# Layer-1 residual stream moved to DRAM tiles, its SBUF slots shared with the scan scratch and the split outputs, and the decay buffers regrouped

A Trainium2 kernel in Tile, reviewed for correctness before it was run.

## The reference

~~~python
import math
import jax
import jax.numpy as jnp
from jax import lax
import numpy as np
D_MODEL = 1024
BATCH = 1
SEQ = 128
DEPTH = 2
DEC_BATCH = 1
DEC_SEQ = 512
PAST_LEN = 128
GRID_W = 64
N_MIXERS = 2
N_CONV_LAYERS = (DEPTH + 1) // 2
N_SSD_LAYERS = DEPTH // 2
CONV_WIDTH = 2 * D_MODEL
CONV_K = 31
SSD_INNER = 2 * D_MODEL
SSD_HEAD_DIM = 64
SSD_HEADS = SSD_INNER // SSD_HEAD_DIM
SSD_GROUPS = 4
D_STATE = 128
SSD_CONV_K = 5
CHUNK = 128
XBC_DIM = SSD_INNER + 2 * SSD_GROUPS * D_STATE
SSD_PROJ_DIM = SSD_INNER + XBC_DIM + 2 * SSD_HEADS
EPS = 1e-6
kernel_name = 'conv_ssd_hybrid_diffusion_step'
def rms_norm(x, g):
    xf = x.astype(jnp.float32)
    y = xf * lax.rsqrt(jnp.mean(xf * xf, axis=-1, keepdims=True) + EPS)
    return (y * g.astype(jnp.float32)).astype(x.dtype)
def layer_norm(x, g, b):
    xf = x.astype(jnp.float32)
    mu = jnp.mean(xf, axis=-1, keepdims=True)
    xc = xf - mu
    var = jnp.mean(xc * xc, axis=-1, keepdims=True)
    y = xc * lax.rsqrt(var + EPS) * g.astype(jnp.float32) + b.astype(jnp.float32)
    return y.astype(x.dtype)
def depthwise_conv(x, w, b):
    k = w.shape[0]
    y = lax.conv_general_dilated(x, w[:, None, :], window_strides=(1,), padding=[(k // 2, k // 2)],
                                 dimension_numbers=('NWC', 'WIO', 'NWC'), feature_group_count=x.shape[-1])
    return y + b
def adaln_params(cond, w, b):
    m = jax.nn.silu(cond) @ w + b
    return jnp.split(m, 3, axis=-1)
def conformer_branch(h, on_grid, w_in, b_in, w_dw, b_dw, ln_g, ln_b, w_out):
    u = h @ w_in + b_in
    a, a_gate, z = jnp.split(u, 3, axis=-1)
    v = a * jax.nn.sigmoid(a_gate)
    nb, length, e = v.shape
    if on_grid:
        rows = length // GRID_W
        v = v.reshape(nb * rows, GRID_W, e)
    v = depthwise_conv(v, w_dw, b_dw).reshape(nb, length, e)
    v = jax.nn.silu(layer_norm(v, ln_g, ln_b))
    return (v * jax.nn.silu(z)) @ w_out
def ssd_scan(x, dt, a_neg, bm, cm, h0):
    f32 = jnp.float32
    b, l, nh, p = x.shape
    g, n = bm.shape[2], bm.shape[3]
    r = nh // g
    c = l // CHUNK
    xdt = (x.astype(f32) * dt[..., None]).reshape(b, c, CHUNK, g, r, p)
    la = jnp.moveaxis((dt * a_neg).reshape(b, c, CHUNK, g, r), 2, -1)
    a_cum = jnp.cumsum(la, axis=-1)
    bc = bm.astype(f32).reshape(b, c, CHUNK, g, n)
    cc = cm.astype(f32).reshape(b, c, CHUNK, g, n)
    lower = jnp.tril(jnp.ones((CHUNK, CHUNK), dtype=bool))
    seg = a_cum[..., :, None] - a_cum[..., None, :]
    decay_mat = jnp.exp(jnp.where(lower, seg, -jnp.inf))
    cb = jnp.einsum('bclgn,bcsgn->bcgls', cc, bc)
    y_diag = jnp.einsum('bcgrls,bcsgrp->bclgrp', cb[:, :, :, None] * decay_mat, xdt)
    decay_to_end = jnp.exp(a_cum[..., -1:] - a_cum)
    chunk_states = jnp.einsum('bcsgn,bcgrs,bcsgrp->bcgrpn', bc, decay_to_end, xdt)
    chunk_decay = jnp.exp(a_cum[..., -1])
    def step(state, inp):
        dec, st = inp
        return state * dec[..., None, None] + st, state
    h0g = h0.astype(f32).reshape(b, g, r, p, n)
    final, prev = lax.scan(step, h0g, (jnp.moveaxis(chunk_decay, 1, 0), jnp.moveaxis(chunk_states, 1, 0)))
    prev = jnp.moveaxis(prev, 0, 1)
    y_off = jnp.einsum('bclgn,bcgrpn,bcgrl->bclgrp', cc, prev, jnp.exp(a_cum))
    y = (y_diag + y_off).reshape(b, l, nh, p)
    return y, final.reshape(b, nh, p, n)
def ssd_branch(h, h0_f, h0_b, w_in, w_conv, b_conv, dt_bias_f, dt_bias_b, a_log_f, a_log_b, d_skip, norm_g, w_out):
    f32 = jnp.float32
    b, l, _ = h.shape
    u = h @ w_in
    z, xbc, dt_raw = jnp.split(u, [SSD_INNER, SSD_INNER + XBC_DIM], axis=-1)
    xbc = jax.nn.silu(depthwise_conv(xbc, w_conv, b_conv))
    xs, bm, cm = jnp.split(xbc, [SSD_INNER, SSD_INNER + SSD_GROUPS * D_STATE], axis=-1)
    xs = xs.reshape(b, l, SSD_HEADS, SSD_HEAD_DIM)
    bm = bm.reshape(b, l, SSD_GROUPS, D_STATE)
    cm = cm.reshape(b, l, SSD_GROUPS, D_STATE)
    dtr_f, dtr_b = jnp.split(dt_raw.astype(f32), 2, axis=-1)
    dt_f = jax.nn.softplus(dtr_f + dt_bias_f.astype(f32))
    dt_b = jax.nn.softplus(dtr_b + dt_bias_b.astype(f32))
    a_f = -jnp.exp(a_log_f.astype(f32))
    a_b = -jnp.exp(a_log_b.astype(f32))
    y_f, s_f = ssd_scan(xs, dt_f, a_f, bm, cm, h0_f)
    flip = lambda t: jnp.flip(t, axis=1)
    y_b, s_b = ssd_scan(flip(xs), flip(dt_b), a_b, flip(bm), flip(cm), h0_b)
    y = y_f + flip(y_b) + d_skip.astype(f32)[:, None] * xs.astype(f32)
    y = y.reshape(b, l, SSD_INNER) * jax.nn.silu(z.astype(f32))
    y = rms_norm(y.reshape(b, l, SSD_GROUPS, SSD_INNER // SSD_GROUPS),
                 norm_g.reshape(SSD_GROUPS, SSD_INNER // SSD_GROUPS)).reshape(b, l, SSD_INNER)
    return y.astype(h.dtype) @ w_out, s_f, s_b
def setup_inputs(seed: int = 0) -> dict:
    key = jax.random.key(seed)
    ks = jax.random.split(key, 32)
    f32 = jnp.float32
    nc, ns = N_CONV_LAYERS, N_SSD_LAYERS
    def nrm(k, shape, s):
        return jax.random.normal(k, shape, f32) * s
    def dt_bias(k):
        dt = jnp.exp(jax.random.uniform(k, (ns, SSD_HEADS), f32, math.log(1e-3), math.log(1e-1)))
        return dt + jnp.log(-jnp.expm1(-dt))
    state_shape = (DEC_BATCH, ns, SSD_HEADS, SSD_HEAD_DIM, D_STATE)
    return {
        'x_prompt': nrm(ks[0], (BATCH, SEQ, D_MODEL), 1.0),
        'x_sample': nrm(ks[1], (DEC_BATCH, DEC_SEQ, D_MODEL), 1.0),
        'state_fwd': nrm(ks[2], state_shape, 0.5),
        'state_bwd': nrm(ks[3], state_shape, 0.5),
        'c': nrm(ks[4], (DEC_BATCH, D_MODEL), 1.0),
        'c_ctx': nrm(ks[5], (D_MODEL,), 1.0),
        'ada_w': nrm(ks[6], (DEPTH, D_MODEL, 3 * D_MODEL), 0.5 * D_MODEL ** -0.5),
        'ada_b': nrm(ks[7], (DEPTH, 3 * D_MODEL), 0.02),
        'norm_g': 1.0 + nrm(ks[8], (DEPTH, D_MODEL), 0.1),
        'conv_w_in': nrm(ks[9], (nc, D_MODEL, 3 * CONV_WIDTH), D_MODEL ** -0.5),
        'conv_b_in': nrm(ks[10], (nc, 3 * CONV_WIDTH), 0.02),
        'conv_w_dw': nrm(ks[11], (nc, CONV_K, CONV_WIDTH), CONV_K ** -0.5),
        'conv_b_dw': nrm(ks[12], (nc, CONV_WIDTH), 0.02),
        'conv_ln_g': 1.0 + nrm(ks[13], (nc, CONV_WIDTH), 0.1),
        'conv_ln_b': nrm(ks[14], (nc, CONV_WIDTH), 0.02),
        'conv_w_out': nrm(ks[15], (nc, CONV_WIDTH, D_MODEL), CONV_WIDTH ** -0.5),
        'ssd_w_in': nrm(ks[16], (ns, D_MODEL, SSD_PROJ_DIM), D_MODEL ** -0.5),
        'ssd_w_conv': nrm(ks[17], (ns, SSD_CONV_K, XBC_DIM), SSD_CONV_K ** -0.5),
        'ssd_b_conv': nrm(ks[18], (ns, XBC_DIM), 0.02),
        'ssd_dt_bias_f': dt_bias(ks[19]),
        'ssd_dt_bias_b': dt_bias(ks[20]),
        'ssd_a_log_f': jnp.log(jax.random.uniform(ks[21], (ns, SSD_HEADS), f32, 1.0, 16.0)),
        'ssd_a_log_b': jnp.log(jax.random.uniform(ks[22], (ns, SSD_HEADS), f32, 1.0, 16.0)),
        'ssd_d': 1.0 + nrm(ks[23], (ns, SSD_HEADS), 0.1),
        'ssd_norm_g': 1.0 + nrm(ks[24], (ns, SSD_INNER), 0.1),
        'ssd_w_out': nrm(ks[25], (ns, SSD_INNER, D_MODEL), SSD_INNER ** -0.5),
        'final_norm_g': 1.0 + nrm(ks[26], (D_MODEL,), 0.1),
    }
def reference(x_prompt, x_sample, state_fwd, state_bwd, c, c_ctx, ada_w, ada_b, norm_g,
              conv_w_in, conv_b_in, conv_w_dw, conv_b_dw, conv_ln_g, conv_ln_b, conv_w_out,
              ssd_w_in, ssd_w_conv, ssd_b_conv, ssd_dt_bias_f, ssd_dt_bias_b, ssd_a_log_f, ssd_a_log_b,
              ssd_d, ssd_norm_g, ssd_w_out, final_norm_g):
    yp = x_prompt
    ys = x_sample
    cond_ctx = c_ctx[None, None, :]
    cond_lat = c[:, None, :]
    new_f = []
    new_b = []
    for i in range(DEPTH):
        j = i // N_MIXERS
        sh_p, sc_p, gt_p = adaln_params(cond_ctx, ada_w[i], ada_b[i])
        sh_s, sc_s, gt_s = adaln_params(cond_lat, ada_w[i], ada_b[i])
        hp = rms_norm(yp, norm_g[i]) * (1.0 + sc_p) + sh_p
        hs = rms_norm(ys, norm_g[i]) * (1.0 + sc_s) + sh_s
        if i % N_MIXERS == 0:
            cw = (conv_w_in[j], conv_b_in[j], conv_w_dw[j], conv_b_dw[j], conv_ln_g[j], conv_ln_b[j], conv_w_out[j])
            out_p = conformer_branch(hp, False, *cw)
            out_s = conformer_branch(hs, True, *cw)
        else:
            sw = (ssd_w_in[j], ssd_w_conv[j], ssd_b_conv[j], ssd_dt_bias_f[j], ssd_dt_bias_b[j],
                  ssd_a_log_f[j], ssd_a_log_b[j], ssd_d[j], ssd_norm_g[j], ssd_w_out[j])
            zero_state = jnp.zeros((yp.shape[0], SSD_HEADS, SSD_HEAD_DIM, D_STATE), jnp.float32)
            out_p, s_f, s_b = ssd_branch(hp, zero_state, zero_state, *sw)
            out_s, _, _ = ssd_branch(hs, state_fwd[:, j], state_bwd[:, j], *sw)
            new_f.append(s_f)
            new_b.append(s_b)
        yp = yp + gt_p * out_p
        ys = ys + gt_s * out_s
    y_prompt = rms_norm(yp, final_norm_g)
    y_sample = rms_norm(ys, final_norm_g)
    new_state_fwd = jnp.stack(new_f, axis=1).astype(x_prompt.dtype)
    new_state_bwd = jnp.stack(new_b, axis=1).astype(x_prompt.dtype)
    return (y_prompt, y_sample, new_state_fwd, new_state_bwd)
_drawn_inputs = setup_inputs
def setup_inputs(seed=0):
    import zlib
    import numpy as np
    out = dict(_drawn_inputs(seed))
    spreads = {}
    factors = {'conv_b_in': 8.0, 'conv_b_dw': 6.715, 'conv_ln_b': 8.0, 'ssd_d': 5.682}
    for name, (base, spread) in spreads.items():
        noise = np.random.default_rng([zlib.crc32(name.encode()), seed]).standard_normal(out[name].shape)
        drawn = base * np.exp(spread * noise) if base else spread * noise
        out[name] = jnp.asarray(drawn.astype(out[name].dtype))
    for name, factor in factors.items():
        out[name] = (out[name] * factor).astype(out[name].dtype)
    return out
~~~

## The kernel before

This version passed the check below.

Parts that the change does not touch are left out, as marked.

~~~python
from contextlib import ExitStack
import concourse.bass as bass
import concourse.tile as tile
from concourse import mybir
from concourse._compat import with_exitstack
F32 = mybir.dt.float32
F32R = mybir.dt.float32r
I32 = mybir.dt.int32
AF = mybir.ActivationFunctionType
ALU = mybir.AluOpType
P = 128
NT = 640
NP = 128
HN = 320
KD = 8
EPS = 1e-6
CK = 31
NH = 32
NG = 4
PW = 642
_C = {}
_n = 0
# ... lines 23 to 28 left out
NCST = _n
# ... lines 30 to 34 left out
def trunk(ctx: ExitStack, tc: tile.TileContext, a: dict):
    nc = tc.nc
    PSUM = bass.MemoryType.PSUM
    gp = ctx.enter_context(tc.tile_pool(name="gp", bufs=1))
    dr = ctx.enter_context(tc.tile_pool(name="dr", bufs=1, space=bass.MemoryType.DRAM))
    V, S, G, T = nc.vector, nc.scalar, nc.gpsimd, nc.tensor
    cst = gp.tile([P, NCST], F32, name="cst")
    nc.sync.dma_start(out=cst, in_=a["cst"][:, 0:NCST])
    cst0 = []
    def c(name, i=0, n=1):
# ... lines 45 to 47 left out
        return cst[:, o : o + n]
    eye = c("eye", 0, 128)
    ones = gp.tile([P, P], F32, name="ones")
    V.memset(ones, 1.0)
    junk = gp.tile([P, 1], F32, name="junk1")
    epsb = gp.tile([P, 1], F32, name="epsb")
    V.memset(epsb, EPS)
    x = []
    for k in range(KD):
        x.append(gp.tile([P, NT], F32, name=f"x{k}"))
    def split_w(src, n, sub, pool=gp, bufs=(2, 3, 3)):
        wf = pool.tile([P, 1024], F32, tag="wf", bufs=bufs[0], name="wf")
        nc.sync.dma_start(out=wf[:, :n], in_=src)
        wh = pool.tile([P, 1024], F32R, tag="wh", bufs=bufs[1], name="wh")
        S.copy(out=wh[:, :n], in_=wf[:, :n])
        wl = pool.tile([P, 1024], F32R, tag="wl", bufs=bufs[2], name="wl")
        sub.tensor_sub(out=wl[:, :n], in0=wf[:, :n], in1=wh[:, :n].bitcast(F32))
        return wh, wl
    ap_ctx = ctx.enter_context(ExitStack())
    ap = ap_ctx.enter_context(tc.tile_pool(name="ap", bufs=1))
    scz = ap.tile([P, KD, 32], F32, name="scz")
# ... lines 69 to 71 left out
    mod = [gp.tile([P, 12, 2, 2], F32, name=f"mod{l}") for l in range(2)]
# ... lines 73 to 76 left out
    def ada_load(l, b, wtile, nk):
        ws = []
        for k0 in range(0, KD, nk):
            w = wtile("wa")
            nc.sync.dma_start(out=w[:, 0 : nk * 256], in_=a["w_ada"][12 * l + b, :, k0 * 256 : (k0 + nk) * 256])
            ws += [w[:, k * 256 : k * 256 + 256] for k in range(nk)]
        return l, b, ws
    def ada_products(ws, ps):
# ... lines 85 to 87 left out
        row = ap.tile([P, 256], F32, tag="ada_row", bufs=2, name="ada_row")
# ... lines 89 to 93 left out
    def ada_bias(l, b, ps, act=False):
        if act:
            for j in range(2):
                S.activation(out=mod[l][:, b, j], in_=ps[:, 2 * j : 2 * j + 2], func=AF.Identity, bias=c("ada_b", 24 * l + 2 * b + j))
        else:
            V.tensor_tensor(out=mod[l][:, b], in0=ps.rearrange("p (j c) -> p j c", c=2), in1=c("ada_b", 24 * l + 2 * b, 2).unsqueeze(2).broadcast_to([P, 2, 2]), op=ALU.add)
    def ada_block(l, b, ws, ps):
        ada_turn(ada_products(ws, ps), ps[:, 256:260])
        ada_bias(l, b, ps[:, 256:260])
    gsc = [gp.tile([P, KD, 2], F32, name=f"gsc{l}") for l in range(2)]
    def ada_scale(l, k):
        S.activation(out=gsc[l][:, k, :], in_=mod[l][:, k, 1], func=AF.Identity, scale=c(f"ng{l}", k), bias=c(f"ng{l}", k))
    EVEN = ((0, HN, 0), (HN, NT, 0))
    ODD = ((0, 384, 0), (384, NT, 128))
# ... lines 108 to 112 left out
    def dense_all(ps, wh, wl, tiles, wofs, banks=EVEN):
        nk = len(tiles)
        for b, (t0, t1, at) in enumerate(banks):
            for k, (hi, lo) in enumerate(tiles):
                ws, wls = wh[:, wofs[k] : wofs[k] + 128], wl[:, wofs[k] : wofs[k] + 128]
                for n, (w, t) in enumerate(((ws, hi), (ws, lo), (wls, hi))):
                    T.matmul(ps[:, b, at : at + t1 - t0], lhsT=w, rhs=t[:, t0:t1], start=k == 0 and n == 0, stop=k == nk - 1 and n == 2)
    SEGS = ((0, slice(0, 64)), (1, slice(64, HN)))
    def halves(t):
        return t.rearrange("p (b n) -> p b n", b=2)
    def gated_residual(l, m, ps):
        for cd, sl in SEGS:
            xv = halves(x[m])[:, :, sl]
            V.scalar_tensor_tensor(out=xv, in0=ps[:, :, sl], scalar=gain(l, m, cd), in1=xv, op0=ALU.mult, op1=ALU.add)
    FIVE = tuple((ch * 128, 128) for ch in range(5))
    def column_sums(ps, tiles, parts=FIVE):
        for i, (t0, nt) in enumerate(parts):
            for n, t in enumerate(tiles):
                last = T.matmul(ps[0:nt, i : i + 1], lhsT=t[:, t0 : t0 + nt], rhs=ones[:, 0:1], start=n == 0, stop=n == len(tiles) - 1)
        return last
    def spread(ps, col, parts=FIVE):
        for i, (t0, nt) in enumerate(parts):
            last = T.matmul(ps[:, t0 : t0 + nt], lhsT=col[0:nt, i : i + 1].broadcast_to([nt, P]), rhs=eye[0:nt, 0:nt], start=True, stop=True)
        return ps[:, 0 : parts[-1][0] + parts[-1][1]], last
    QN = 160
# ... lines 138 to 149 left out
    def hbuf(name, dt=F32R):
        return gp.tile([P, NT], dt, tag="hT", bufs=16, name=name)
    def modulate(l, k, t, o, sub=V, act=False):
        hi, lo = hbuf("h_hi"), hbuf("h_lo")
        for cd, sl in SEGS:
            tv = halves(t)[:, :, sl]
            ov, hv = (halves(z)[:, :, sl] if l == 0 else halves(z[:, 0:NP] if cd == 0 else z[:, NP:NT]) for z in (o, hi))
            sc, sh = gsc[l][:, k, cd : cd + 1], shift(l, k, cd)
            S.activation(out=hv, in_=tv, func=AF.Identity, scale=sc, bias=sh)
            if act:
                S.activation(out=ov, in_=tv, func=AF.Identity, scale=sc, bias=sh)
            else:
                V.tensor_scalar(out=ov, in0=tv, scalar1=sc, scalar2=sh, op0=ALU.mult, op1=ALU.add)
        sub.tensor_sub(out=lo, in0=o, in1=hi.bitcast(F32))
        return hi, lo
    def keep_order(begun):
        prev = {}
        for ins in nc.cur_bb.bb.instructions[begun:]:
            e = str(ins.engine)
            if e in prev:
                tc.add_manual_dep(ins, prev[e], mybir.DependencyInfo(mybir.DependencyClass.NoSync, mybir.DependencyReason.DATA), reason="order")
# ... lines 171 to 174 left out
    pp = ctx.enter_context(tc.tile_pool(name="l0ps", bufs=1, space=PSUM))
    def mm(name):
        return pp.tile([P, 2, 512], F32, tag="mm", bufs=2, name=name)
    tm_ctx = ctx.enter_context(ExitStack())
    tmp = tm_ctx.enter_context(tc.tile_pool(name="tm", bufs=1))
    cst0.append(tmp.tile([P, NCST0], F32, name="cst0"))
    px_ctx = ExitStack()
    px = px_ctx.enter_context(tc.tile_pool(name="xps", bufs=1, space=PSUM))
    with tc.tile_pool(name="sp", bufs=1) as sp, tc.tile_pool(name="sps", bufs=1, space=PSUM) as sps:
        def stt(name):
            return sp.tile([P, NT], F32, tag="st", bufs=11, name=name)
        def wat(name):
            return sp.tile([P, 1024], F32, tag="wa", bufs=12, name=name)
        def ada(k):
            ada_block(*ada_load(0, k, wat, 4), sps.tile([P, 512], F32, tag="ada", bufs=2, name="ada"))
            ada_scale(0, k)
        def product(k, xr):
            h.append(modulate(0, k, xr[k], stt("modo"), V, k % 2 == 1))
            for (g, ps), (wh, wl) in zip(first, wfirst):
                dense(ps, wh, wl, k * 128, *h[k], k == 0, k == 7)
        for k in range(KD):
            nc.sync.dma_start(out=x[k], in_=a["x"][:, k, :])
        rps = px.tile([P, 2, 512], F32, tag="x", bufs=1, name="rps")
        with tc.high_priority(offset=1000):
            for k in range(KD):
                sq = stt("rms_sq")
                S.activation(out=sq, in_=x[k], func=AF.Square)
                quarter_sums(rps[:, 0, 320:480], sq, k == 0, k == KD - 1)
            pr0 = quarter_spread(rps, quarter_rstd(rps[:, 0, 320:480], 1024, lambda name: sp.tile([P, QN], F32, name=name)))
            rs0 = stt("rs0")
            S.copy(out=halves(rs0), in_=pr0)
        S.activation(out=junk, in_=rs0[:, 0:1], func=AF.Sigmoid)
        wfirst = []
        for k, (g, where) in enumerate(((16, {}), (0, {}), (17, dict(pool=sp, bufs=(1, 1, 1))))):
            ada(k)
            wfirst.append(split_w(a["w_in1"][g], 1024, G, **where))
        first = [(16, mm("u16_")), (0, mm("u0_")), (17, px.tile([P, 2, 512], F32, tag="x", bufs=1, name="u17_"))]
        nc.sync.dma_start(out=cst0[0], in_=a["cst"][:, NCST : NCST + NCST0])
        xr = []
        for k in range(KD):
            if k < 5:
                ada(k + 3)
            xr.append(stt("xr"))
            V.tensor_mul(out=halves(xr[k]), in0=halves(x[k]), in1=halves(rs0) if k else pr0)
            product(k, xr)
    with tc.tile_pool(name="l0", bufs=1) as lp:
        def cs(name, dt=F32):
            return lp.tile([P, NT], dt, tag="cs", bufs=32, name=name)
        ssum = lp.tile([P, 2, QN], F32, name="ssum")
        LAG = 10
        Z_AT = {5: (0,), 10: (1,), 13: (2,), 14: (3, 4), 15: (5, 6)}
        Z_END = list(range(7, 16))
# ... lines 227 to 230 left out
        def z_more(n):
            for _ in range(min(n, len(Z_END))):
                z_tile(Z_END.pop(0))
        ahead = []
# ... lines 235 to 245 left out
        for i in range(3):
            t = lp.tile([P, 2, 30], F32, name=f"eb{i}")
            G.memset(t, 0.0)
            eb.append(t)
        def sigmoid(i, psg):
            sg = tmp.tile([P, NT], F32, tag="tm", bufs=2, name="sg")
            S.activation(out=halves(sg), in_=psg[:, :, 0:HN], func=AF.Sigmoid, bias=c("b_in", 16 + i))
            return sg
        def gate(i, sg, psa):
            v = tmp.tile([P, NT], F32, tag="v", bufs=4, name="v")
# ... lines 256 to 261 left out
        def conv(items, npool, final=False):
            order = sorted((t for t in range(CK) if t != 15), key=lambda t: -abs(t - 15))
            late, taps = order[:npool], order[npool:]
            accs = [cvp.tile([P, 1024], F32, tag="cva", bufs=2, name="cva")[:, 0:NT] for _ in items]
# ... lines 266 to 274 left out
            for (i, v), acc in zip(items, accs):
# ... lines 276 to 285 left out
                pr = lp.tile([P, 2, 15, 15], F32, tag="pr", bufs=1, name="seam")
# ... lines 287 to 292 left out
                for tap in late:
                    d = tap - 15
                    lo, hi = max(0, -d), min(64, 64 - d)
                    tp = lp.tile([P, 10, 52], F32, tag="tp", bufs=3, name="tp")
# ... lines 297 to 306 left out
        def ln_sums(i, ps):
            sq = tmp.tile([P, NT], F32, tag="tm", bufs=2, name="sq")
# ... lines 309 to 352 left out
        cvp = pa_ctx.enter_context(tc.tile_pool(name="cvps", bufs=1, space=PSUM))
# ... lines 354 to 378 left out
        pst = cvp.tile([P, 1024], F32, tag="cva", bufs=2, name="pst").rearrange("p (a n) -> p a n", a=2)
        for i in range(LAG, 16):
            sq = tmp.tile([P, NT], F32, tag="tm", bufs=2, name="sq")
# ... lines 382 to 387 left out
        mr = lp.tile([P, 2, QN], F32, name="mr")
        todo = []
        def then(ins):
            if todo:
                tc.add_manual_dep(ins.ins, todo[-1].ins.name, mybir.DependencyInfo(mybir.DependencyClass.NoSync, mybir.DependencyReason.DATA), reason="order")
            todo.append(ins)
        with tc.high_priority(offset=1000):
            V.tensor_add(out=ssum, in0=ssum, in1=pst[:, :, 0:QN])
            mq, rq = mr[:, 0], mr[:, 1]
            S.mul(out=mq, in_=ssum[:, 0], mul=1.0 / 2048)
            msq = lp.tile([P, QN], F32, name="msq")
# ... lines 399 to 403 left out
            mu = tmp.tile([P, NT], F32, tag="tm", bufs=2, name="mu")
            rl = tmp.tile([P, NT], F32, tag="tm", bufs=2, name="rl")
            pmr = [cvp.tile([P, 1024], F32, tag="cva", bufs=2, name="pmr").rearrange("p (b n) -> p b n", b=2) for _ in range(2)]
# ... lines 407 to 412 left out
        def normalise(i):
            t = cvp.tile([P, 1024], F32, tag="cva", bufs=2, name="cn")[:, 0:NT]
            then(V.tensor_sub(out=t, in0=cv[i], in1=mu))
            then(V.tensor_mul(out=t, in0=t, in1=rl))
            S.activation(out=t, in_=t, func=AF.Silu, scale=c("ln_g", i), bias=c("ln_b", i))
            scaled.append(t)
        def gate_z(i):
            then(V.tensor_mul(out=sz[i], in0=scaled[i], in1=sz[i]))
            hi = cs("y_hi", F32R) if i < 9 else hbuf("y_hi")
            S.copy(out=hi, in_=sz[i])
            lo = cs("y_lo", F32R)
            G.tensor_sub(out=lo, in0=sz[i], in1=hi.bitcast(F32))
            yh.append(hi)
            yl.append(lo)
        for i in range(17):
            if i < 16:
# ... lines 429 to 436 left out
        def mo(name):
            return cvp.tile([P, 1024], F32, tag="cva", bufs=2, name=name).rearrange("p (b n) -> p b n", b=2)
        for k in range(KD):
            ada_scale(1, k)
        sqs = []
        for pi, (m0, nm) in enumerate(((0, 3), (3, 3), (6, 2))):
            if pi != 1:
                loaded += [ada_load(1, 8 + pi + b, cst_w if pi else lambda name: hbuf(name, F32), 2) for b in range(2)]
            pss = [(mm if pi == 0 and j < 2 or pi and j else mo)(f"o{m0 + j}_") for j in range(nm)]
            for kp in range(8):
                wh, wl = w_next()
# ... lines 448 to 451 left out
            for j in range(nm):
                m = m0 + j
                gated_residual(0, m, pss[j])
                sq = cs("rms_sq")
                S.activation(out=sq, in_=x[m], func=AF.Square)
                if m == 0:
                    acc = sq
                elif m < 6:
                    V.tensor_add(out=acc, in0=acc, in1=sq)
                else:
                    sqs.append(sq)
        wfirst = [split_w(a["w_dt"], 1024, V), split_w(a["w_xbc"][0], 1024, V)]
        pgs = []
        def gates(n):
            for _ in range(n):
                if not pgs or len(pgs[-1][1]) == 2:
                    pgs.append((mo("ada"), []))
                l, b, ws = loaded.pop(0)
                pgs[-1][1].append((l, b, ada_products(ws, pgs[-1][0][:, len(pgs[-1][1]), :])))
        rps = mm("rps")
        gates(2)
        quarter_sums(rps[:, 0, HN : HN + QN], acc, True, False)
        for n, sq in enumerate(sqs):
            quarter_sums(rps[:, 0, HN : HN + QN], sq, False, n == 1)
        gates(2)
        rs1 = quarter_spread(rps, quarter_rstd(rps[:, 0, HN : HN + QN], 1024, lambda name: lp.tile([P, QN], F32, name=name)))
        for ps, blocks in pgs:
            for n, (l, b, row) in enumerate(blocks):
                ada_turn(row, ps[:, n, 256:260])
                ada_bias(l, b, ps[:, n, 256:260])
        first = [mm("dt"), mm("xs")]
        h = []
        xr = []
        for k in range(KD):
            xr.append(cs("xr"))
            V.tensor_mul(out=halves(xr[k]), in0=halves(x[k]), in1=rs1)
            h.append(modulate(1, k, xr[k], cs("modo"), V, k % 2 == 1))
            for ps, (wh, wl) in zip(first, wfirst):
                dense(ps, wh, wl, k * 128, *h[k], k == 0, k == 7, ODD)
    tm_ctx.close()
    ap_ctx.close()
    l1_ctx = ctx.enter_context(ExitStack())
    lp = l1_ctx.enter_context(tc.tile_pool(name="l1", bufs=1))
    if True:
        def t2k(name):
            return lp.tile([P, 656], F32, tag="xs", bufs=3, name=name)
        def tnt(name):
            return t2k(name)[:, 0:NT]
        def in_tile(name, src):
            ps = mm(name)
            wh, wl = split_w(src, 1024, V)
            dense_all(ps, wh, wl, h, [k * 128 for k in range(KD)], ODD)
            return ps
        up = []
        for i in range(2):
            t = lp.tile([P, 646], F32, name=f"up{i}")
            G.memset(t[:, 0:2], 0.0)
            G.memset(t[:, 130:132], 0.0)
            G.memset(t[:, 644:646], 0.0)
            up.append(t)
        nup = [0]
        def evacuate(ps):
            u = up[nup[0] % 2]
            nup[0] += 1
            S.copy(out=u[:, 2:130], in_=ps[:, 0, 0:NP])
            S.copy(out=halves(u[:, 132:644]), in_=ps[:, :, 128:384])
            return u
        msk = lp.tile([P, P], I32, name="msk")
        nc.sync.dma_start(out=msk, in_=a["msk"])
        colt = [lp.tile([P, 5, P], F32, name=f"cols{n}") for n in (1, 2)]
        cols1, cols2 = ([t[:, ch, :] for ch in range(5)] for t in colt)
        decb = lp.tile([P, P, 3], F32, name="decb")
        acd = dr.tile([P, 384], F32, name="acd")
        decd = dr.tile([P, 3], F32, name="decd")
        def at(back, ch, h):
            return 64 * back + 32 * (ch // 3) + h, ch % 3 * 128
        def tr(name):
            return lp.tile([P, NT], F32, tag="yhl", bufs=8, name=name)[:, 0:384]
        def chunks(t):
            return t.rearrange("p (c l) -> p c l", l=128)
        xr, rp, e, q, t, u, v, one = (tr(n) for n in ("xr", "rp", "e", "q", "t", "u", "v", "one"))
        G.memset(xr, 0.0)
        G.memset(one, 1.0)
        G.memset(chunks(one)[0:64, :, 0:1], 0.0)
        G.memset(chunks(one)[64:128, :, 127:128], 0.0)
        with tc.high_priority(offset=1000):
            an = lp.tile([P, 1], F32, name="an")
            S.activation(out=an, in_=c("alog"), func=AF.Exp)
            pdt = first[0]
            for r in (0, 64):
                S.activation(out=xr[r : r + 32, :], in_=pdt[r : r + 32, 0, 0:384], func=AF.Identity, bias=c("dtb")[r : r + 32, :])
                V.tensor_scalar(out=xr[r + 32 : r + 64, 0:256], in0=pdt[r + 32 : r + 64, 1, 128:384], scalar1=c("dtb")[r + 32 : r + 64, :], scalar2=None, op0=ALU.add)
        first[1] = evacuate(first[1])
        pa_ctx.close()
        pq = ctx.enter_context(tc.tile_pool(name="l1ps", bufs=1, space=PSUM))
        with tc.high_priority(offset=1000):
            V.scalar_tensor_tensor(out=e, in0=xr, scalar=-1.0, in1=xr, op0=ALU.mult, op1=ALU.min)
            S.activation(out=e, in_=e, func=AF.Exp)
            V.tensor_scalar(out=rp, in0=xr, scalar1=0.0, scalar2=None, op0=ALU.max)
            S.activation(out=v, in_=rp, func=AF.Exp, scale=-1.0)
            V.tensor_scalar(out=q, in0=e, scalar1=2.0, scalar2=None, op0=ALU.add)
            V.reciprocal(out=q, in_=q)
            V.tensor_mul(out=t, in0=e, in1=q)
            V.tensor_mul(out=t, in0=t, in1=t)
            V.tensor_scalar(out=u, in0=t, scalar1=1.0 / 17, scalar2=None, op0=ALU.mult)
            for n in (15, 13, 11, 9, 7, 5, 3):
                V.scalar_tensor_tensor(out=u, in0=u, scalar=1.0 / n, in1=t, op0=ALU.add, op1=ALU.mult)
# ... lines 559 to 568 left out
            V.tensor_tensor_scan(out=ac[64:128, ::-1], data0=one[64:128, ::-1], data1=q[64:128, ::-1], initial=0.0, op0=ALU.mult, op1=ALU.add)
            nc.sync.dma_start(out=acd, in_=ac)
            V.tensor_sub(out=chunks(t)[0:64], in0=chunks(ac)[0:64, :, 127:128].broadcast_to([64, 3, 128]), in1=chunks(ac)[0:64])
            V.tensor_sub(out=chunks(t)[64:128], in0=chunks(ac)[64:128, :, 0:1].broadcast_to([64, 3, 128]), in1=chunks(ac)[64:128])
# ... lines 573 to 578 left out
            de = lp.tile([P, 3], F32, name="de")
            V.tensor_copy(out=de[0:64, :], in_=chunks(ea)[0:64, :, 127])
            V.tensor_copy(out=de[64:128, :], in_=chunks(ea)[64:128, :, 0])
            nc.sync.dma_start(out=decd, in_=de)
            nc.sync.dma_start(out=decb, in_=decd.unsqueeze(0).broadcast_to([P, P, 3]))
            for n, z in enumerate((v, ea, t, e)):
                pt = pq.tile([P, 512], F32, tag="b", bufs=3, name="pt")
# ... lines 586 to 591 left out
        def xbc(name, j, tag, bufs):
            u = evacuate(in_tile(name, a["w_xbc"][j])) if j else first.pop()
            acc = lp.tile([P, PW], F32, tag=tag, bufs=bufs, name=name)
            S.activation(out=acc, in_=u[:, 0:PW], func=AF.Identity, scale=c("w_c", j * 5), bias=c("b_c", j))
# ... lines 596 to 600 left out
        def cofs(ch):
            return 0 if ch == 0 else 2 + ch * 128
        D8 = lambda ap: ap.rearrange("p (h q) -> p h q", h=8)
        def bc64(cols, o):
            return cols[:, o : o + 8].unsqueeze(2).broadcast_to([P, 8, 64])
        grp = {}
        def to_tokens(src, dst):
            for c0, c1 in ((1, 5), (0, 1)):
                pt = pq.tile([P, 512], F32, tag="tr", bufs=1, name="ptx")
# ... lines 610 to 612 left out
        def phase_x(g):
            xt = lp.tile([P, 5, 512], F32, tag="xt", bufs=2, name="xt")
# ... lines 615 to 619 left out
        def phase_bc(g):
            B = xbc("B", 16 + g, "bc", 2)
            Bt = lp.tile([P, 5, 128], F32, tag="Bt", bufs=1, name="Bt")
            to_tokens(B, Bt)
            yield
            C = xbc("C", 20 + g, "bc", 2)
# ... lines 626 to 628 left out
        def phase_z(g):
            zt = grp[g]["zt"] = lp.tile([P, 4, NT], F32, tag="zs", bufs=1, name="zs")
            for j in range(4):
                with ExitStack() as hold:
                    if g and j == 2:
                        hold.enter_context(tc.issue_after(last_spread[g - 1].ins))
                    ps = in_tile("pz", a["w_z"][4 * g + j])
                zh = halves(zt[:, j])
                S.activation(out=zh[:, :, 64:HN], in_=ps[:, :, 128:384], func=AF.Silu)
                S.activation(out=zh[:, :, 0:64], in_=ps[:, 0, 0:NP].rearrange("p (b n) -> p b n", b=2), func=AF.Silu)
                yield
        def phase_b(g):
# ... lines 641 to 643 left out
            for st, key, c0 in ((sf, "st_f", 1), (sb, "st_b", 4)):
                st[c0] = lp.tile([P, 512], F32, tag="st", bufs=6, name=f"{key}{c0}")
                nc.sync.dma_start(out=st[c0], in_=a[key][g])
            def chunk_state(ch, back):
                xw = lp.tile([P, 512], F32, tag="xw", bufs=2, name="xw")
                G.tensor_mul(out=D8(xw), in0=D8(xt[ch]), in1=bc64(cols2[ch], 32 * back + o8))
                ps = pq.tile([P, 512], F32, tag="b", bufs=3, name="pst")
                T.matmul(ps, lhsT=Bt[:, ch, :], rhs=xw, start=True, stop=True)
                return ps
            def chain(step, back):
                st = sb if back else sf
                ch = 4 - step if back else 1 + step
                nx = ch - 1 if back else ch + 1
                ps = chunk_state(ch, back)
                st[nx] = lp.tile([P, 512], F32, tag="st", bufs=6, name="stn")
# ... lines 659 to 662 left out
            def spare(name):
                return pq.tile([P, 512], F32, tag="b", bufs=3, name=name) if g < 3 else pq.tile([P, 512], F32, tag="tr", bufs=1, name=name)
            def final_prompt(back):
                ps = chunk_state(0, back)
                o = lp.tile([P, 512], F32, tag="st", bufs=6, name="stp")
                S.copy(out=o, in_=ps)
                nc.sync.dma_start(out=a["o_st"][back, g], in_=o)
            def decays(ch):
                gfs = []
                for hq in range(2):
                    gf = lp.tile([P, 512], F32, tag="gf", bufs=5, name="gf").rearrange("p (h n) -> p h n", h=4)
                    gb = lp.tile([P, 512], F32, tag="gf", bufs=5, name="gb").rearrange("p (h n) -> p h n", h=4)
                    for back, gt in enumerate((gf, gb)):
                        o = 32 * back + o8 + 4 * hq
                        r, col = at(back, ch, o8 + 4 * hq)
                        nc.sync.dma_start(out=gt, in_=acd[r : r + 4, col : col + 128].unsqueeze(0).broadcast_to([P, 4, 128]))
                        G.tensor_sub(out=gt, in0=gt, in1=cols1[ch][:, o : o + 4].unsqueeze(2).broadcast_to([P, 4, 128]))
                    V.copy_predicated(out=gf, mask=msk.unsqueeze(1).broadcast_to([P, 4, 128]), data=gb)
                    with ExitStack() as hold:
                        if True:
                            hold.enter_context(tc.issue_after(grp[g]["silu"].ins))
                            if g:
                                hold.enter_context(tc.issue_after(last_root[g - 1].ins))
                        S.activation(out=gf, in_=gf, func=AF.Exp)
                    gfs.append(gf)
                return gfs
            def chunk_y(ch, gfs):
                l0 = cofs(ch)
                pcb = pq.tile([P, 512], F32, tag="b", bufs=3, name="pcb")
                T.matmul(pcb[:, 0:128], lhsT=B[:, l0 : l0 + 128], rhs=C[:, l0 : l0 + 128], start=True, stop=True)
                cbd = lp.tile([P, 1], F32, tag="cbd", bufs=2, name="cbd")
                V.scalar_tensor_tensor(out=pcb[:, 128:256], in0=pcb[:, 0:128], scalar=1.0, in1=eye, op0=ALU.mult, op1=ALU.mult, accum_out=cbd)
                co = lp.tile([P, 8], F32, tag="co", bufs=2, name="co")
                V.scalar_tensor_tensor(out=co, in0=cols2[ch][:, 96 + o8 : 104 + o8], scalar=cbd, in1=c("d", o8, 8), op0=ALU.mult, op1=ALU.add)
                y = lp.tile([P, 512], F32, tag="y", bufs=2, name="y")
                G.tensor_mul(out=D8(y), in0=D8(xt[ch]), in1=co.unsqueeze(2).broadcast_to([P, 8, 64]))
                for gf in gfs:
                    V.tensor_mul(out=gf, in0=gf, in1=pcb[:, 0:128].unsqueeze(1).broadcast_to([P, 4, 128]))
                if ch:
                    for st, o in ((sf, 64 + o8), (sb, 96 + o8)):
                        po = pq.tile([P, 512], F32, tag="b", bufs=3, name="po")
                        T.matmul(po, lhsT=C[:, l0 : l0 + 128], rhs=st[ch], start=True, stop=True)
                        yo = lp.tile([P, 512], F32, tag="yo", bufs=2, name="yo")
                        V.tensor_mul(out=D8(yo), in0=D8(po), in1=bc64(cols1[ch], o))
                        G.tensor_add(out=y, in0=y, in1=yo)
                py = pq.tile([P, 512], F32, tag="b", bufs=3, name="py")
# ... lines 709 to 711 left out
                yt = lp.tile([P, 512], F32, tag="yo", bufs=2, name="yt")
# ... lines 713 to 718 left out
                if ch:
                    t0 = (0, 64, 192, 384, 512)[ch]
                    zv, yv = zt[:, :, t0 : t0 + 128], yt.rearrange("p (j n) -> p j n", j=4)
                else:
                    zv, yv = zt.rearrange("p j (b n) -> p j b n", b=2)[:, :, :, 0:64], yt.rearrange("p (j b n) -> p j b n", j=4, b=2)
                V.tensor_mul(out=zv, in0=zv, in1=yv)
            for s in range(3):
                chain(s, 0)
                yield
            for back in range(2):
                final_prompt(back)
            yield
            zt = grp[g]["zt"]
            yh, yl = [], []
            grp[g].update(yh=yh, yl=yl)
            for j in range(4):
                for lst in (yh, yl):
                    lst.append(lp.tile([P, NT], F32R, tag="yhl", bufs=8, name="yhl") if g < 3 else hbuf("yhl"))
            def normalised(sides):
                ps = {b: spare("rms") for b in sides}
                sums = ps[sides[0]][:, HN : HN + QN]
                rows, tok = slice(64 * sides[0], 64 * sides[-1] + 64), slice(HN * sides[0], HN * sides[-1] + HN)
                for j in range(4):
                    sqs = []
                    for b in sides:
                        sqs.append(lp.tile([P, 512], F32, tag=("xw", "yo")[b], bufs=2, name="ysq"))
                        S.activation(out=sqs[-1][:, 0:HN], in_=zt[:, j, b * HN : b * HN + HN], func=AF.Square)
# ... lines 746 to 749 left out
                r = lp.tile([P, QN], F32, tag="rq", bufs=1, name="rq")[rows]
# ... lines 751 to 755 left out
                for j in range(4):
                    t = zt[:, j]
                    for b in sides:
                        sl = slice(b * HN, b * HN + HN)
                        V.scalar_tensor_tensor(out=t[:, sl], in0=t[:, sl], scalar=c("sn_g", 4 * g + j), in1=ps[b][:, 0:HN], op0=ALU.mult, op1=ALU.mult)
                    S.copy(out=yh[j][:, tok], in_=t[:, tok])
                    V.tensor_sub(out=yl[j][:, tok], in0=t[:, tok], in1=yh[j][:, tok].bitcast(F32))
                    yield
            order = (4, 3, 2, 1, 0) if g < 3 else (4, 3, 0, 2, 1)
            gfs = decays(order[0])
            for n, ch in enumerate(order):
# ... lines 767 to 771 left out
                chunk_y(ch, ready)
                if not PRE and n < 4:
                    gfs = decays(order[n + 1])
                yield
                if g == 3 and n == 2:
                    yield from normalised((1,))
            yield from normalised((0, 1) if g < 3 else (0,))
        def out2(g):
            yh, yl = grp[g]["yh"], grp[g]["yl"]
            for mp in range(4):
                wh, wl = split_w(a["w_out2"][g, mp], 1024, G)
                for j in range(2):
                    ps = mm("o2")
                    dense_all(ps, wh, wl, list(zip(yh, yl)), [k * 256 + j * 128 for k in range(4)])
                    gated_residual(1, 2 * mp + j, ps)
                yield
        AHEAD = 1000
        PRE = True
        def rest(*gens):
            for g in gens:
                for _ in g:
                    pass
        rest(phase_x(0))
        for g in range(NG):
            rest(phase_bc(g))
            rest(phase_z(g))
            if g:
                rest(out2(g - 1))
            with tc.high_priority(offset=AHEAD):
                rest(phase_b(g))
            if g < 3:
                rest(phase_x(g + 1))
        yh, yl = grp[3]["yh"], grp[3]["yl"]
        w = {}
        for mp in range(4):
            if mp < 3:
                wh, wl = split_w(a["w_out2"][3, mp], 1024, V)
                for k in range(4):
                    w[k, mp] = wh[:, k * 256 : k * 256 + 256], wl[:, k * 256 : k * 256 + 256]
                continue
            wf = gp.tile([P, 1024], F32, tag="wf", bufs=2, name="wf")
            nc.sync.dma_start(out=wf, in_=a["w_out2"][3, mp])
            for kp in range(2):
                wh, wl = hbuf("wh3")[:, 0:512], hbuf("wl3")[:, 0:512]
                S.copy(out=wh, in_=wf[:, kp * 512 : kp * 512 + 512])
                V.tensor_sub(out=wl, in0=wf[:, kp * 512 : kp * 512 + 512], in1=wh.bitcast(F32))
                for k in range(2):
                    w[2 * kp + k, mp] = wh[:, k * 256 : k * 256 + 256], wl[:, k * 256 : k * 256 + 256]
        parts = ((0, 128), (128, 128), (256, 64))
        for b in (1, 0):
            tok = slice(b * HN, b * HN + HN)
            acc = lp.tile([P, HN], F32, tag="xs", bufs=3, name="acc")
            for m in range(KD):
                ps = mm("o2")[:, 0, 0:HN]
                for k in range(4):
                    wh, wl = (z[:, m % 2 * 128 : m % 2 * 128 + 128] for z in w[k, m // 2])
                    for n, (wt, t) in enumerate(((wh, yh[k]), (wh, yl[k]), (wl, yh[k]))):
                        T.matmul(ps, lhsT=wt, rhs=t[:, tok], start=k == 0 and n == 0, stop=k == 3 and n == 2)
                for cd, sl in SEGS:
                    xv = x[m][:, tok][:, sl]
                    V.scalar_tensor_tensor(out=xv, in0=ps[:, sl], scalar=gain(1, m, cd), in1=xv, op0=ALU.mult, op1=ALU.add)
                if m == 0:
                    S.activation(out=acc, in_=x[m][:, tok], func=AF.Square)
                else:
                    sq = lp.tile([P, HN], F32, tag="xs", bufs=3, name="sq")
                    S.activation(out=sq, in_=x[m][:, tok], func=AF.Square)
                    if m < KD - 1:
                        V.tensor_add(out=acc, in0=acc, in1=sq)
            ps = pq.tile([P, 512], F32, tag="b", bufs=3, name="rps")
            column_sums(ps[:, 384:387], [acc, sq], parts)
            rc = gp.tile([P, 5], F32, tag="rc", bufs=1, name="rc")
# ... lines 843 to 846 left out
            for k in range(KD):
                o = lp.tile([P, 512], F32, tag="st", bufs=6, name="fo")[:, 0:HN]
                V.scalar_tensor_tensor(out=o, in0=x[k][:, tok], scalar=c("fg", k), in1=rs, op0=ALU.mult, op1=ALU.mult)
                nc.sync.dma_start(out=a["o_y"][:, k, tok], in_=o)
def layout(inp):
    import numpy as np
# ... lines 853 to 855 left out
    xa = np.concatenate([f["x_prompt"].reshape(2, 64, 1024), f["x_sample"].reshape(2, 256, 1024)], axis=1)
    z["x"] = con(xa.reshape(NT, KD, P).transpose(2, 1, 0))
    blocks = [(k, 8 + k) for k in range(8)] + [(16 + 2 * k, 17 + 2 * k) for k in range(4)]
    wa = f["ada_w"].reshape(2, KD, P, 24, 128)
    z["w_ada"] = con(np.stack([wa[:, :, :, list(b)] for b in blocks], axis=1).transpose(0, 1, 3, 2, 4, 5)).reshape(24, P, 2048)
    z["w_in1"] = con(f["conv_w_in"][0].reshape(KD, P, 48, 128).transpose(2, 1, 0, 3)).reshape(48, P, 1024)
    wo = f["conv_w_out"][0].reshape(8, 2, P, 1024)
    for i, (m0, nm) in enumerate(((0, 3), (3, 3), (6, 2))):
        z[f"w_out1_{i}"] = con(wo[:, :, :, m0 * 128 : (m0 + nm) * 128].transpose(0, 2, 1, 3)).reshape(8, P, 2 * nm * 128)
    wi = f["ssd_w_in"][0]
    z["w_xbc"] = con(wi[:, 2048:5120].reshape(KD, P, 24, 128).transpose(2, 1, 0, 3)).reshape(24, P, 1024)
    z["w_z"] = con(wi[:, 0:2048].reshape(KD, P, 16, 128).transpose(2, 1, 0, 3)).reshape(16, P, 1024)
    def rows4(v):
        return np.concatenate([v[0:32], v[0:32], v[32:64], v[32:64]])
    wd = rows4(wi[:, 5120:5184].T).T.reshape(KD, P, 128)
    z["w_dt"] = con(wd.transpose(1, 0, 2)).reshape(P, 1024)
    z["w_out2"] = con(f["ssd_w_out"][0].reshape(4, 4, P, 4, 256).transpose(0, 3, 2, 1, 4)).reshape(4, 4, P, 1024)
# ... lines 873 to 888 left out
    put("ada_b", np.stack([f["ada_b"].reshape(2, 24, P)[:, list(b)] for b in blocks], axis=1).reshape(48, P).T)
    put("cond", np.stack([f["c_ctx"].reshape(KD, P).T, f["c"][0].reshape(KD, P).T], axis=-1).reshape(P, 16))
    put("w_c", f["ssd_w_conv"][0].reshape(5, 24, P).transpose(2, 1, 0).reshape(P, 120))
    put("b_c", cols(f["ssd_b_conv"][0]))
    put("sn_g", cols(f["ssd_norm_g"][0]))
    put("dtb", rows4(np.concatenate([f["ssd_dt_bias_f"][0], f["ssd_dt_bias_b"][0]]))[:, None])
    put("alog", rows4(np.concatenate([f["ssd_a_log_f"][0], f["ssd_a_log_b"][0]]))[:, None])
    sel = np.zeros((P, 2), np.float32)
    for q in range(0, P, 32):
        sel[q, 0] = sel[q + 1, 1] = 1.0
    put("sel", sel)
    put("eye", np.eye(P, dtype=np.float32))
    put("d", np.broadcast_to(f["ssd_d"][0][None, :], (P, NH)))
    z["cst"] = cs
    z["msk"] = np.tril(np.ones((P, P), np.int32), -1)
    return z
OUTS = {"o_y": (P, KD, NT), "o_st": (2, NG, P, 512)}
def unlayout(o_y, o_st):
# ... lines 907 to 909 left out
    return (
        np.ascontiguousarray(y[:, :64]).reshape(1, NP, 1024),
        np.ascontiguousarray(y[:, 64:]).reshape(1, NT - NP, 1024),
        st[0],
        st[1],
    )
def kernel(**inputs):
# ... lines 917 to 921 left out
    for n, v in arrays.items():
        aps[n] = nc.dram_tensor(n, v.shape, mybir.dt.from_np(v.dtype), kind="ExternalInput").ap()
    for n, s in OUTS.items():
        aps[n] = nc.dram_tensor(n, s, F32, kind="ExternalOutput").ap()
# ... lines 926 to 930 left out
~~~

## The change

During layer 1 the eight residual tiles `x` sit idle in SBUF for most of the time. The change parks them in DRAM tiles `xd`, streams each one through a three-deep `res` ring when `out2` adds a group's contribution, and reloads them as `xf` for the last group. The eight freed slots, now one tag `xT`, serve the softplus/cumsum scratch `tr` and the `yhl` hi/lo pairs, which leave the `l1` pool. The space saved there pays for the `res` ring and for separate, deeper rings for `gf` and `gb`.

~~~diff
--- before.py
+++ after.py
@@ -53,9 +53,9 @@
     epsb = gp.tile([P, 1], F32, name="epsb")
     V.memset(epsb, EPS)
     x = []
     for k in range(KD):
-        x.append(gp.tile([P, NT], F32, name=f"x{k}"))
+        x.append(gp.tile([P, NT], F32, tag="xT", bufs=8, name=f"x{k}"))
     def split_w(src, n, sub, pool=gp, bufs=(2, 3, 3)):
         wf = pool.tile([P, 1024], F32, tag="wf", bufs=bufs[0], name="wf")
         nc.sync.dma_start(out=wf[:, :n], in_=src)
         wh = pool.tile([P, 1024], F32R, tag="wh", bufs=bufs[1], name="wh")
@@ -119,11 +119,11 @@
                     T.matmul(ps[:, b, at : at + t1 - t0], lhsT=w, rhs=t[:, t0:t1], start=k == 0 and n == 0, stop=k == nk - 1 and n == 2)
     SEGS = ((0, slice(0, 64)), (1, slice(64, HN)))
     def halves(t):
         return t.rearrange("p (b n) -> p b n", b=2)
-    def gated_residual(l, m, ps):
+    def gated_residual(l, m, ps, xm=None):
         for cd, sl in SEGS:
-            xv = halves(x[m])[:, :, sl]
+            xv = halves(x[m] if xm is None else xm)[:, :, sl]
             V.scalar_tensor_tensor(out=xv, in0=ps[:, :, sl], scalar=gain(l, m, cd), in1=xv, op0=ALU.mult, op1=ALU.add)
     FIVE = tuple((ch * 128, 128) for ch in range(5))
     def column_sums(ps, tiles, parts=FIVE):
         for i, (t0, nt) in enumerate(parts):
@@ -478,14 +478,16 @@
         for ps, blocks in pgs:
             for n, (l, b, row) in enumerate(blocks):
                 ada_turn(row, ps[:, n, 256:260])
                 ada_bias(l, b, ps[:, n, 256:260])
+        xd = [dr.tile([P, NT], F32, name=f"xd{k}") for k in range(KD)]
         first = [mm("dt"), mm("xs")]
         h = []
         xr = []
         for k in range(KD):
             xr.append(cs("xr"))
             V.tensor_mul(out=halves(xr[k]), in0=halves(x[k]), in1=rs1)
+            nc.sync.dma_start(out=xd[k], in_=x[k])
             h.append(modulate(1, k, xr[k], cs("modo"), V, k % 2 == 1))
             for ps, (wh, wl) in zip(first, wfirst):
                 dense(ps, wh, wl, k * 128, *h[k], k == 0, k == 7, ODD)
     tm_ctx.close()
@@ -525,9 +527,9 @@
         decd = dr.tile([P, 3], F32, name="decd")
         def at(back, ch, h):
             return 64 * back + 32 * (ch // 3) + h, ch % 3 * 128
         def tr(name):
-            return lp.tile([P, NT], F32, tag="yhl", bufs=8, name=name)[:, 0:384]
+            return gp.tile([P, NT], F32, tag="xT", bufs=8, name=name)[:, 0:384]
         def chunks(t):
             return t.rearrange("p (c l) -> p c l", l=128)
         xr, rp, e, q, t, u, v, one = (tr(n) for n in ("xr", "rp", "e", "q", "t", "u", "v", "one"))
         G.memset(xr, 0.0)
@@ -669,10 +671,10 @@
                 nc.sync.dma_start(out=a["o_st"][back, g], in_=o)
             def decays(ch):
                 gfs = []
                 for hq in range(2):
-                    gf = lp.tile([P, 512], F32, tag="gf", bufs=5, name="gf").rearrange("p (h n) -> p h n", h=4)
-                    gb = lp.tile([P, 512], F32, tag="gf", bufs=5, name="gb").rearrange("p (h n) -> p h n", h=4)
+                    gf = lp.tile([P, 512], F32, tag="gf", bufs=6, name="gf").rearrange("p (h n) -> p h n", h=4)
+                    gb = lp.tile([P, 512], F32, tag="gb", bufs=5, name="gb").rearrange("p (h n) -> p h n", h=4)
                     for back, gt in enumerate((gf, gb)):
                         o = 32 * back + o8 + 4 * hq
                         r, col = at(back, ch, o8 + 4 * hq)
                         nc.sync.dma_start(out=gt, in_=acd[r : r + 4, col : col + 128].unsqueeze(0).broadcast_to([P, 4, 128]))
@@ -732,9 +734,9 @@
             yh, yl = [], []
             grp[g].update(yh=yh, yl=yl)
             for j in range(4):
                 for lst in (yh, yl):
-                    lst.append(lp.tile([P, NT], F32R, tag="yhl", bufs=8, name="yhl") if g < 3 else hbuf("yhl"))
+                    lst.append(gp.tile([P, NT], F32R, tag="xT", bufs=8, name="yhl") if g < 3 else hbuf("yhl"))
             def normalised(sides):
                 ps = {b: spare("rms") for b in sides}
                 sums = ps[sides[0]][:, HN : HN + QN]
                 rows, tok = slice(64 * sides[0], 64 * sides[-1] + 64), slice(HN * sides[0], HN * sides[-1] + HN)
@@ -777,14 +779,24 @@
                     yield from normalised((1,))
             yield from normalised((0, 1) if g < 3 else (0,))
         def out2(g):
             yh, yl = grp[g]["yh"], grp[g]["yl"]
+            res = []
+            def load():
+                if len(res) < KD:
+                    res.append(lp.tile([P, NT], F32, tag="res", bufs=3, name="res"))
+                    nc.sync.dma_start(out=res[-1], in_=xd[len(res) - 1])
+            load()
+            load()
             for mp in range(4):
                 wh, wl = split_w(a["w_out2"][g, mp], 1024, G)
                 for j in range(2):
+                    m = 2 * mp + j
                     ps = mm("o2")
                     dense_all(ps, wh, wl, list(zip(yh, yl)), [k * 256 + j * 128 for k in range(4)])
-                    gated_residual(1, 2 * mp + j, ps)
+                    gated_residual(1, m, ps, res[m])
+                    nc.sync.dma_start(out=xd[m], in_=res[m])
+                    load()
                 yield
         AHEAD = 1000
         PRE = True
         def rest(*gens):
@@ -801,8 +813,11 @@
                 rest(phase_b(g))
             if g < 3:
                 rest(phase_x(g + 1))
         yh, yl = grp[3]["yh"], grp[3]["yl"]
+        for k in range(KD):
+            x[k] = gp.tile([P, NT], F32, tag="xT", bufs=8, name=f"xf{k}")
+            nc.sync.dma_start(out=x[k], in_=xd[k])
         w = {}
         for mp in range(4):
             if mp < 3:
                 wh, wl = split_w(a["w_out2"][3, mp], 1024, V)
~~~

## The check

The check is the build for the chip, then a run in the instruction-level simulator with its race detector on. The run must end, and the outputs must be finite and agree with the reference within bounds. The ways it can end:

A. it passes
B. a data race: two accesses to the same memory (SBUF, PSUM or DRAM) that nothing orders, a PSUM bank conflict among them
C. a semaphore race: a wait that different increments can meet, or an increment or clear that is not ordered with a wait and can change what the wait sees
D. deadlock or hang: instructions wait on each other for ever, whether the build finds the cycle, the simulator stops, or the run times out
E. NaN or inf turns up in an output or on the way
F. wrong values: finite, but they differ from the reference by more than the check allows
G. a read of memory that was never written or still holds another tile's data, or an access out of bounds
H. the build refuses the kernel: no space, an operand or instruction that the hardware rules do not allow, or a check of the builder such as low-precision accumulation
I. the chip stops the program with an error

## The review, before the run

**Space.** The `l1` pool loses `yhl`, 8 × 2560 = 20480 B per partition. It gains `res`, 3 × 2560 = 7680 B, and goes from 5 to 11 decay tiles of 2048 B, which adds 12288 B. That is 19968 B added against 20480 B removed, so the pool shrinks by 512 B. In `gp`, eight tiles of 2560 B stay eight tiles of 2560 B. Mixing F32 and F32R under one tag already happened under `yhl` and `hT`.

**Slots of `xT` (8).** The order of first writes is x0..x7, the eight `tr` tiles, `yhl` of groups 0, 1 and 2 (8 each), then xf0..xf7.
- The last accessors of the old `x[k]` are `V.tensor_mul(out=halves(xr[k]), in0=halves(x[k]), in1=rs1)` and `nc.sync.dma_start(out=xd[k], in_=x[k])`. Neither depends on a `tr` tile, so the slots come free.
- The `tr` tiles end with the transposes into `colt` and the DMAs to `acd`, well before the first `normalised`.
- `yhl` of group g (g = 1, 2) needs group g−1 released. `rest(out2(g - 1))` is traced before `phase_b(g)`, so its reads come earlier.
- `xf` needs group 2 released by `out2(2)`, which is traced before `phase_b(3)`. Group 3 uses `hbuf`, not `xT`.

**Holds.** `phase_z` holds its third projection behind `last_spread[g - 1]`. That spread precedes the `yhl` writes of group g−1 and needs nothing traced later. In `mm` order `out2(g-2)` precedes `phase_x(g)` and `phase_z(g)`. `zs` has one slot. `zt(g)` therefore waits for `normalised` of g−1, which waits for `out2(g-2)`, which has no hold. No cycle closes.

**Ring `res` (3).** Two loads come first, then one after each store. At trip m the list holds min(m+2, 8) tiles, so `res[m]` always exists. The load of tile m+2 reuses the slot of m−1, whose last accessor is its store to `xd[m-1]`, already issued. The guard `len(res) < KD` stops the loads at eight.

**DRAM ordering.** `xd` tiles come from the tile pool `dr`, so Tile tracks them as it does `acd` and `decd`.
- The load in `out2(g)` reads what `out2(g-1)` stored, a tracked read after write.
- The second store to `xd[m]` follows its load through `res[m]`, and Tile also records the write after read.
- `nc.sync.dma_start(out=x[k], in_=xd[k])` follows the store of `out2(2)`.
- The Trainium skill's page on DMA says a shared queue does not order dependent DMAs. Here the order comes from Tile's semaphores, not from the use of `nc.sync`.

**Values.** `x[k]` is parked after `gated_residual(0, m)`, so `xd` starts from the layer-0 result. Groups 0 to 2 accumulate in fp32 through `xd`, and the tail adds group 3 on `xf`. `res` has the token layout of `x`, so `halves` and `SEGS` pick the same prompt and sample columns. `xm=None` keeps the layer-0 call unchanged. `x` is rebound before the tail reads `x[m]`, and no visible line between the parking and that point touches the old tiles.

**Uninitialised or stale reads.** A `tr` tile uses only columns 0:384, and the visible readers stay inside that view. `yhl` for g < 3 is written over `tok` = 0:640 by `normalised((0, 1))`. `res` and `xf` are loaded whole.

**Decay rings.** One call of `decays` takes two `gf` and two `gb`. With one chunk prepared ahead, four `gf` are live against six slots. A `gb` ends at `copy_predicated`, which has no hold. The Exp hold on `last_root[g - 1]` points backwards in code order.

**PSUM.** No bank, tag or accumulation flag changes. The residual add still reads one PSUM operand, with the other operand in SBUF.

**Least trusted.** The `xT` hand-over x → `tr` → `yhl` → `xf` deserves the least trust, because it spans DMA, GpSimd, ScalarE, VectorE and PE. An omitted line that still reads an old `x` or names the old `yhl` tag would break it. The visible lines give no sign of one.

A 90%, B 2%, C 1%, D 3%, E 0.5%, F 1%, G 1%, H 1.3%, I 0.2%.

Forecast: A.

## The result

The version passed the check. It also gave the right result on a Trainium2 chip.

## Which parts matter

Each of these was run through the same check:

- the change without its part at lines 488 to 529 (from `h.append(modulate(1, k, xr[k], cs("modo"), V, k % 2 == 1))`) of the kernel before: was refused by the build ("ValueError: Not enough space for pool "l1" with 131.53125 kb per partition, max_allocated=0 in MemoryType.SB. There was 113.125 kb per partition left /   Pool allocated at kernel.py:495 /   line 941, in kernel: trunk(tc, aps)")
- the change without its part at lines 673 to 674 (from `gf = lp.tile([P, 512], F32, tag="gf", bufs=5, name="gf").rearrange("p `) of the kernel before: passed the check

## Why

**Space.** This is the one place a partial run decides. Leaving out the part at lines 488 to 529 was refused: `Not enough space for pool "l1" with 131.53125 kb per partition`, with 113.125 kb left. That part holds the move of `tr` from `lp` to `gp`. With `tr` on its old tag, `l1` again carries eight slots of 640 × 4 B, which is 20 kb. Subtracting gives 111.53125 kb for the full change, so it fits with 1.59375 kb to spare.

The same sum gives about 112.03 kb for `l1` in the kernel before. The change drops 20 kb of `yhl`, then adds 7.5 kb of `res` and 12 kb of decay buffers.

The refused version also seems to lack `nc.sync.dma_start(out=xd[k], in_=x[k])`. Its pool is reported at line 495, one line below its place in the kernel before. The full change inserts two lines above it. The refusal came first, so no run shows what a missing store does. By reading, the first `res` loads would take `xd` tiles never written, which is a fault whether it shows as a refused read or as NaN (not run).

**The shared `xT` slots.** Eight slots pass from `x` to `tr`, to `yhl` of groups 0, 1 and 2, and then to `xf`. At each step the last reader stands earlier in the code than the next first write:
- `x[k]` ends with the multiply into `xr[k]` and the store to `xd[k]`, both before the `tr` tiles.
- The visible `tr` uses end before `rest(phase_b(g))` first runs.
- `yhl` of group g−1 is read by `rest(out2(g - 1))`, which precedes `rest(phase_b(g))`.
- `xf` follows `out2(2)`, and group 3 takes `hbuf("yhl")` instead.

If `out2(g - 1)` were traced after `phase_b(g)`, the writes of group g would stand before the reads that free their slots. Whether the scheduler would bring the reads forward or the build would report a deadlock is not shown (not run).

**The residual in DRAM.** `xd` comes from the pool `dr`, as `acd` and `decd` already did in the passing kernel. Tile therefore orders each store against the next group's load. In one group, the store of `res[m]` follows the residual add in place, and the add follows the load, all through the same SBUF tile. The final `nc.sync.dma_start(out=x[k], in_=xd[k])` comes after the last store.

Had `gated_residual` kept `x[m]` in layer 1, the old `x` tiles would not have been released before `out2`, while the `tr` tiles, on which `out2` depends, need their slots; by reading, that is a cycle (not run). Had the rebinding `x[k] = gp.tile(...)` been left out, the reads in the tail would have held the slots in the same way (not run).

**The `res` ring.** Two loads come before the loop and one after each store. At trip m, m + 2 tiles exist, up to eight. Tile m + 2 takes the slot of tile m − 1, whose store belongs to the trip before.

**Numbers.** The parking copies are fp32 to fp32. Groups 0 to 3 are still added in the same order with the same operation.

**Decay rings.** Leaving out lines 673 to 674 passed, so correctness does not need the split into `gf` and `gb`.

**Not settled.** Some readers of the `tr` tiles stand in omitted lines. That Tile tracks DRAM tiles is inferred from the earlier use of `acd` and `decd` and from the pass under the race detector. No run isolates it.

## On a chip

Here the chip run is reported right, so the simulator pass is not the only evidence. The skill page "DMA: Bandwidth & Descriptors" says DMAs on one queue do not order a read after an earlier write. The store and reload of `xd` on the chip therefore rest on the semaphore waits and not on both using `nc.sync`; how far one right run covers that timing is not shown.

## The review in hindsight

The forecast was right. The step that decided it was following `xT` through x, `tr`, `yhl` and `xf`, and finding for each hand-over a last reader earlier in the code than the next first write.

The space sum, "the pool shrinks by 512 B", agrees with the later refusal. The quoted 131.53125 kb less the 20 kb of `tr` leaves 111.53125 kb against 113.125 kb. The review had shown only that `l1` did not grow, which is enough because the kernel before had fitted.

The review did not say that this saving depends on `tr` and `yhl` leaving `l1` together. While either stays there, the tag keeps all eight slots. It also put the counts for the decay rings in terms of the new depth of six. The partial run shows that the old shared ring of five was enough to pass the check, so the outcome did not turn on that count.

The sentence "`xd` tiles come from the tile pool `dr`, so Tile tracks them as it does `acd` and `decd`" is an argument by analogy. It held, but no partial run tests it.

## What to carry to other kernels

When freed slots pay for new buffers, add up the pool with each user of the old tag left in place: here one remaining user of a tag kept the full 20 kb in the pool, and the build refused that version. When tiles of different lifetimes share a tag, list the first writes in code order and check that the last access to each tenant stands before the first write of the next. When a value is parked in DRAM and read back, look for a tracked dependency, because a shared DMA queue does not order the two.
